# A change to a kernel

A Trainium2 kernel in Tile for eight cores. Each change is traced through the code before it is run; then its result is given, and at the end why.

## The inputs

From the reference program:

~~~python
D_MODEL = 1024
BATCH = 1
SEQ = 512
DEPTH = 1
HEAD_DIM = 64
N_MIX_HEADS = D_MODEL // HEAD_DIM
HEADS_PER_MIXER = N_MIX_HEADS // 4
GROUP_WIDTH = HEADS_PER_MIXER * HEAD_DIM
Q_BLOCK = 128
MOBA_BLOCK = 256
MOBA_TOPK = 3
MLA_Q_RANK = D_MODEL // 4
MLA_KV_RANK = D_MODEL // 8
MLA_NOPE = HEAD_DIM
MLA_ROPE = HEAD_DIM // 2
MLA_V = HEAD_DIM
ROPE_THETA = 10000.0
DILATED_BRANCHES = ((128, 1), (512, 4), (2048, 16))
SWA_WINDOW = 128
SWA_KV_HEADS = 2
SWA_KV_WIDTH = SWA_KV_HEADS * HEAD_DIM
D_FF = 4 * D_MODEL
EPS = 1e-6
NEG = -1e30
COL_WIDTHS = (GROUP_WIDTH, GROUP_WIDTH, GROUP_WIDTH,
              MLA_Q_RANK, MLA_KV_RANK, MLA_ROPE,
              GROUP_WIDTH, GROUP_WIDTH, GROUP_WIDTH,
              GROUP_WIDTH, SWA_KV_WIDTH, SWA_KV_WIDTH)
IN_COLS = sum(COL_WIDTHS)
kernel_name = "hybrid_parallel_moba_mla_dilated_swa"
_drawn_inputs = setup_float32
def setup_float32(seed: int = 0) -> dict:
    key = jax.random.key(0)
    ks = jax.random.split(key, 24)
    f = jnp.float32
    H = HEADS_PER_MIXER
    w = lambda k, shape, fan_in: jax.random.normal(k, shape, f) * (fan_in ** -0.5)
    g = lambda k, shape: 1.0 + 0.02 * jax.random.normal(k, shape, f)
    return {
        "x": jax.random.normal(ks[0], (BATCH, SEQ, D_MODEL), f),
        "attn_norm_g": g(ks[1], (DEPTH, D_MODEL)),
        "w_in": w(ks[2], (DEPTH, D_MODEL, IN_COLS), D_MODEL),
        "moba_q_g": g(ks[3], (DEPTH, HEAD_DIM)),
        "moba_k_g": g(ks[4], (DEPTH, HEAD_DIM)),
        "mla_qlat_g": g(ks[5], (DEPTH, MLA_Q_RANK)),
        "mla_kvlat_g": g(ks[6], (DEPTH, MLA_KV_RANK)),
        "mla_w_uq": w(ks[7], (DEPTH, MLA_Q_RANK, H * (MLA_NOPE + MLA_ROPE)), MLA_Q_RANK),
        "mla_w_ukv": w(ks[8], (DEPTH, MLA_KV_RANK, H * (MLA_NOPE + MLA_V)), MLA_KV_RANK),
        "mla_q_g": g(ks[9], (DEPTH, MLA_NOPE + MLA_ROPE)),
        "mla_k_g": g(ks[10], (DEPTH, MLA_NOPE + MLA_ROPE)),
        "dil_q_g": g(ks[11], (DEPTH, HEAD_DIM)),
        "dil_k_g": g(ks[12], (DEPTH, HEAD_DIM)),
        "swa_q_g": g(ks[13], (DEPTH, HEAD_DIM)),
        "swa_k_g": g(ks[14], (DEPTH, HEAD_DIM)),
        "swa_sinks": 0.5 * jax.random.normal(ks[15], (DEPTH, H), f),
        "group_out_g": g(ks[16], (DEPTH, 4, GROUP_WIDTH)),
        "w_o": w(ks[17], (DEPTH, D_MODEL, D_MODEL), D_MODEL),
        "mlp_norm_g": g(ks[18], (DEPTH, D_MODEL)),
        "w_up": w(ks[19], (DEPTH, D_MODEL, D_FF), D_MODEL),
        "w_down": w(ks[20], (DEPTH, D_FF, D_MODEL), D_FF),
    }
def setup_float32(seed=0):
    import zlib
    import numpy as np
    out = dict(_drawn_inputs(seed))
    spreads = {}
    factors = {'moba_q_g': 8.0,
     'moba_k_g': 8.0,
     'mla_qlat_g': 7.415,
     'mla_kvlat_g': 4.609,
     'mla_q_g': 6.94,
     'mla_k_g': 7.186,
     'dil_q_g': 8.0,
     'dil_k_g': 8.0,
     'swa_q_g': 8.0,
     'swa_k_g': 8.0,
     'swa_sinks': 8.0,
     'group_out_g': 3.773,
     'mlp_norm_g': 3.826}
    for name, (base, spread) in spreads.items():
        noise = np.random.default_rng([zlib.crc32(name.encode()), seed]).standard_normal(out[name].shape)
        drawn = base * np.exp(spread * noise) if base else spread * noise
        out[name] = __import__('jax').numpy.asarray(drawn.astype(out[name].dtype))
    for name, factor in factors.items():
        out[name] = (out[name] * factor).astype(out[name].dtype)
    return out
def setup_inputs():
    return {k: jnp.asarray(v).astype(jnp.bfloat16) for k, v in setup_float32(0).items()}
~~~

## The kernel

This version passes the check below.

~~~python
import numpy as np
import ml_dtypes
from contextlib import ExitStack
from concourse import mybir, bass
BF = mybir.dt.bfloat16
F16 = mybir.dt.float16
F32 = mybir.dt.float32
I32 = mybir.dt.int32
ACT = mybir.ActivationFunctionType
ALU = mybir.AluOpType
AXL = mybir.AxisListType
G8 = [list(range(8))]
EPS = 1e-6
NEG = -1e30
bf16 = ml_dtypes.bfloat16
def input_shard_spec():
    ab = ("core_a", "core_b")
    al = ("core_a", "core_b", "hbm")
    return {
        "mla_w_uq": (None, None, ab),
        "mla_w_ukv": (None, None, ab),
        "swa_sinks": (None, ab),
        "w_up": (None, None, al),
        "w_down": (None, al, None),
    }
def _consts():
    idx = np.arange(1, 13, dtype=np.float32).reshape(4, 3)
    slopes = np.exp2(-8.0 * idx / 12).astype(np.float32)
    i = np.arange(128)
    pos = np.arange(512).astype(np.float32)
    q, k = i[:, None], i[None, :]
    tri = np.where(k <= q, 0.0, NEG)
    prev = np.where(k > q, 0.0, NEG)
    dil = np.zeros((128, 512))
    for d in range(4):
        rel = q - k + d * 128
        c = ((rel <= 128) * 1 + (rel % 4 == 0) * 1 + (rel % 16 == 0) * 1) * (rel >= 0)
        dil[:, (3 - d) * 128:(4 - d) * 128] = np.where(c > 0, np.log(np.maximum(c, 1)), NEG)
    inv = 1.0 / (10000.0 ** (np.arange(0, 32, 2, dtype=np.float32) / 32))
    ang = pos[None, :] * inv[:, None]
    c, s = np.cos(ang), np.sin(ang)
    cs = np.concatenate([c, c, -s, s], 0).astype(np.float32)
    al = np.zeros((4, 9, 512), np.float32)
    ks = np.zeros((4, 6, 513), np.float32)
    qs = np.ones((4, 6, 512), np.float32)
    for h in range(4):
        for m in range(3):
            v = (slopes[h, m] * pos).astype(np.float32)
            for j in range(3):
                hi = v.astype(np.float16).astype(np.float32)
                al[h, m * 3 + j] = hi
                v = v - hi
        ks[h, 0:3, 0:512] = qs[h, 3:6] = al[h, 6:9]
        ks[h, 3:6, 512] = 1
    p = np.arange(128)
    g = (p[:, None] % 32 == p[None, :] % 32) * 1.0
    sel = np.zeros((128, 4, 64))
    for t in range(4):
        sel[p, t, t * 16 + p % 16] = 1
    dup = np.zeros((128, 128))
    for r in range(64):
        dup[64 + r, r % 32] = dup[64 + r, 32 + r % 32] = 1
    am = np.concatenate([prev, tri, dup[:, 0:64]], 1)
    bm = np.concatenate([tri, dil], 1)
    gl = np.concatenate([g, sel.reshape(128, 256)], 1)
    return (np.eye(128).astype(bf16), am.astype(bf16), bm.astype(bf16), gl.astype(bf16),
            cs, al[:, 0:6].astype(np.float16), ks.astype(np.float16), qs.astype(np.float16))
def kernel(tc, ins, outs):
    nc = tc.nc
    out = outs[0][0]
    id_d, am_d, bm_d, gl_d, cs_d, al_d, ks_d, qs_d = [
        nc.inline_tensor(a, name="kc%d" % i) for i, a in enumerate(_consts())]
    x = ins["x"][0]
    w_in = ins["w_in"][0].rearrange("(k p) c -> p k c", p=128)
    with ExitStack() as st_:
        st_.enter_context(tc.manual_schedule())
        sb = st_.enter_context(tc.sbuf_pool(name="sb", bufs=1))
        wk = st_.enter_context(tc.sbuf_pool(name="wk", bufs=2))
        ps = st_.enter_context(tc.psum_pool(name="ps", bufs=1))
        dma = nc.sync.dma_start
        pdma = nc.gpsimd.dma_start
        identt = sb.tile([128, 128], BF, name="ident")
        nc.scalar.dma_start(out=identt[:], in_=id_d[:, :])
        ident = identt[:]
        xb = sb.tile([128, 4, 1024], BF, name="xb")
        grA = sb.tile([8, 128], BF, name="grA")
        nc.scalar.dma_start(out=grA[:], in_=ins["attn_norm_g"][0].rearrange("(k p) -> k p", p=128))
        grK = sb.tile([3, 128], BF, name="grK")
        grR = sb.tile([3, 128], BF, name="grR")
        grM = sb.tile([2, 128], BF, name="grM")
        sk = sb.tile([65, 1], BF, name="sk")
        grL = sb.tile([16, 128], BF, name="grL")
        pdma(out=grK[0:1, :], in_=ins["mla_kvlat_g"][:, :])
        pdma(out=grK[1:3, :], in_=ins["mla_qlat_g"][0].rearrange("(k p) -> k p", p=128))
        for m, nm in enumerate(("moba", "dil", "swa")):
            pdma(out=grR[m:m + 1, 0:64], in_=ins[nm + "_q_g"][:, :])
            pdma(out=grR[m:m + 1, 64:128], in_=ins[nm + "_k_g"][:, :])
        pdma(out=grM[0:1, 0:96], in_=ins["mla_q_g"][:, :])
        pdma(out=grM[1:2, 0:96], in_=ins["mla_k_g"][:, :])
        wl = sb.tile([128, 8, 448], BF, name="wl")
        dma(out=wl[:, 0:4, 0:416], in_=w_in[:, 0:4, 768:1184])
        ones = sb.tile([128, 128], BF, name="ones")
        nc.vector.memset(ones[:], 1.0)
        ones = ones[:]
        pid = nc.partition_id()
        h = pid // 2
        b = pid % 2
        xo = sb.tile([64, 1024], BF, name="xo")
        dma(out=xo[:], in_=x.rearrange("(t r a) c -> r t a c", t=4, r=8)[bass.ds(pid, 1)][0])
        dma(out=wl[:, 4:8, 0:416], in_=w_in[:, 4:8, 768:1184])
        for i in range(4):
            dma(out=xb[:, i, :], in_=x[i * 128:(i + 1) * 128, :])
        nc.scalar.preload_act_table_set("natural_log_exp_and_others")
        epsc = sb.tile([128, 1], F32, name="epsc")
        nc.vector.memset(epsc[:], EPS)
        bd64 = sb.tile([128, 128], BF, name="bd64")
        nc.vector.memset(bd64[:], 0.0)
        nc.vector.memset(bd64[0:64, 0:64], 1 / 64)
        nc.vector.memset(bd64[64:128, 64:128], 1 / 64)
        ones96 = sb.tile([128, 128], BF, name="ones96")
        nc.vector.memset(ones96[:], 0.0)
        nc.vector.memset(ones96[0:96], 1.0)
        o96s = sb.tile([96, 128], BF, name="o96s")
        nc.vector.memset(o96s[:], 1 / 96)
        latSi = sb.tile([128, 4, 32], I32, name="latS")
        latS = latSi[:].bitcast(F16)
        nc.vector.memset(latSi[0:64, 3, :], 0)
        kT = [sb.tile([70, 513], F16, name="kT%d" % m) for m in range(2)]
        qT = [sb.tile([70, 512], F16, name="qT%d" % m) for m in range(2)]
        for m in range(2):
            nc.vector.memset(qT[m][64:67], 1.0)
        nc.vector.memset(kT[0][0:64, 512:513], 0.0)
        def gains(dst, n, *rows):
            pg_ = ps.tile([128, 16], BF, name="pgf", tag="st", bufs=1)
            o = 0
            for r, k in rows:
                nc.tensor.transpose(pg_[:, o:o + k], r, ident[0:k, 0:k])
                o += k
            nc.vector.tensor_copy(dst, pg_[:, 0:n])
        def dummies(n):
            pw = ps.tile([128, 512], F32, name="pw", tag="mm", bufs=3)
            for _ in range(n):
                nc.tensor.matmul(pw[:, 0:128], ones, ones, start=True, stop=True)
        gal = sb.tile([128, 11], F32, name="gal")
        ga, glt = gal[:, 0:8], gal[:, 8:11]
        xg = sb.tile([128, 8, 4, 128], F16, name="xg")
        rx = sb.tile([128, 4], F32, name="rx")
        def row_d3():
            d3s.clear()
            d3 = sb.tile([3, 512], BF, name="d3")
            nc.gpsimd.tensor_copy(d3[:].rearrange("p (t r a) -> p t r a", t=4, r=8), latAi[:].bitcast(BF)[0:3, :, 3, :].rearrange("p r (t a) -> p t r a", t=4))
            d3s.append(d3)
            return d3
        def row_rx(d3):
            prx = ps.tile([128, 4], F32, name="prx", tag="o", bufs=2)
            for i in range(4):
                nc.tensor.matmul(prx[:, i:i + 1], d3[:, i * 128:(i + 1) * 128], ones[0:3, 0:1], start=True, stop=True)
            lnx = sb.tile([128, 4], F32, name="lnx")
            nc.scalar.activation(lnx[:], prx[:], ACT.Ln)
            nc.scalar.activation(rx[:], lnx[:], ACT.Exp, scale=-0.5)
        e3 = sb.tile([3, 128], BF, name="e3")
        nc.vector.memset(e3[:], EPS)
        def x_T(i, tag="tp", bufs=2):
            tp = ps.tile([128, 8, 128], BF, name="tp", tag=tag, bufs=bufs)
            for k in range(8):
                nc.tensor.transpose(tp[:, k, :], xb[:, i, k * 128:(k + 1) * 128], ident)
            return tp
        def x_ev(i, tp, lo=0, hi=8):
            nc.vector.tensor_tensor(xg[:, lo:hi, i, :], tp[:, lo:hi, :], ga[:, lo:hi].unsqueeze(2).to_broadcast([128, hi - lo, 128]), ALU.mult)
        def x_ev_act(i, tp):
            for k in range(8):
                nc.scalar.activation(xg[:, k, i, :], tp[:, k, :], ACT.Copy, scale=ga[:, k:k + 1])
        xk = lambda k: xg[:, k].rearrange("p b c -> p (b c)")
        soi = sb.tile([128, 4, 66], I32, name="soi")
        so = soi[:].bitcast(BF)
        soq = soi[:].bitcast(F32)[:, :, 64:66]
        wo = sb.tile([128, 2, 4, 1024], BF, name="wo")
        wu = sb.tile([128, 8, 512], BF, name="wu")
        wd = sb.tile([128, 4, 1024], BF, name="wd")
        gls = sb.tile([128, 384], BF, name="gls")
        def late_loads():
            dma(out=gls[:], in_=gl_d[:, :])
            wod = ins["w_o"][0].rearrange("(m2 bb h d) c -> m2 bb d h c", m2=2, bb=2, h=4)
            for bb in range(2):
                for m2 in range(2):
                    dma(out=wo[m2 * 64:(m2 + 1) * 64, bb], in_=wod[m2, bb])
            dma(out=wu[:], in_=ins["w_up"][0].rearrange("(k p) c -> p k c", p=128))
            dma(out=wd[:], in_=ins["w_down"][0].rearrange("(k p) c -> p k c", p=128))
        def rsq(dst, src, bias=None):
            ln = wk.tile([128, 512], F32, name="ln")
            if bias is None:
                nc.scalar.activation(ln[:], src, ACT.Ln)
            else:
                nc.scalar.activation(ln[:], src, ACT.Ln, bias=bias)
            nc.scalar.activation(dst, ln[:], ACT.Exp, scale=-0.5)
        def qk_block(pqk, w, i):
            for k in range(8):
                nc.tensor.matmul(pqk[:, i * 128:(i + 1) * 128], w[:, k, :], xg[:, k, i, :], start=(k == 0), stop=(k == 7))
        def qk_pass(w, gq, gk, qT, kT, pqk=None):
            if pqk is None:
                pqk = ps.tile([128, 512], F32, name="pqk", tag="mm", bufs=3)
                for k in range(8):
                    nc.tensor.matmul(pqk[:], w[:, k, :], xk(k), start=(k == 0), stop=(k == 7))
                yield
            sqm = wk.tile([128, 512], BF, name="sq", tag="sq", bufs=3)
            nc.scalar.activation(sqm[:], pqk[:], ACT.Square)
            yield
            st = ps.tile([128, 512], F32, name="st", tag="st", bufs=1)
            nc.tensor.matmul(st[:], e3[:], d3s[0][:], start=True, stop=False)
            nc.tensor.matmul(st[:], bd64[:], sqm[:], start=False, stop=True)
            ri = wk.tile([128, 512], F32, name="rinv", tag="rinv")
            rsq(ri[:], st[:])
            yield
            nc.vector.scalar_tensor_tensor(kT[0:64, 0:512], pqk[64:128], gk, ri[64:128], ALU.mult, ALU.mult)
            nc.vector.scalar_tensor_tensor(qT[0:64], pqk[0:64], gq, ri[0:64], ALU.mult, ALU.mult)
            yield
        d3s = []
        def v_block(pv, wv, i):
            for k in range(8):
                nc.tensor.matmul(pv[:, i, :], xg[:, k, i, :], wv(k), start=(k == 0), stop=(k == 7))
        def v_rows(vt, wv):
            pv = ps.tile([128, 4, 64], F32, name="pv", tag="o", bufs=2)
            for i in range(4):
                v_block(pv, wv, i)
            v_ev(vt, pv)
        def v_ev(vt, pv):
            nc.vector.tensor_tensor(vt, pv[:], rx[:].unsqueeze(2).to_broadcast([128, 4, 64]), ALU.mult)
        def unit(m, t, qT, kT, vt, lo, mask, sink=False, rq=None):
            n = (t + 1 - lo) * 128
            e = n + sink
            S = ps.tile([128, 512], F32, name="S", tag="mm", bufs=3)
            qs = qT[:, t * 128:(t + 1) * 128]
            d = max(n - mask.shape[-1], 0)
            if d:
                nc.tensor.matmul(S[:, 0:d], qs, kT[:, lo * 128:lo * 128 + d], start=True, stop=True)
            nc.tensor.matmul(S[:, d:n], qs, kT[:, lo * 128 + d:(t + 1) * 128], start=True, stop=False)
            nc.tensor.matmul(S[:, d:n], ident, mask[:, mask.shape[-1] - (n - d):], start=False, stop=True)
            if sink:
                nc.tensor.matmul(S[:, n:e], qs, kT[:, 512:513], start=True, stop=True)
            yield
            nm = wk.tile([128, 1], F32, name="nm", bufs=4)
            nc.vector.tensor_reduce(nm[:], S[:, 0:e], AXL.X, ALU.max, negate=True)
            if rq is not None:
                nc.vector.tensor_tensor(nm[:], nm[:], rq[:, t:t + 1], ALU.mult)
            P = wk.tile([128, 512], BF, name="P", bufs=3)
            l = wk.tile([128, 1], F32, name="l", bufs=4)
            if rq is not None:
                nc.scalar.activation(P[:, 0:e], S[:, 0:e], ACT.Exp, bias=nm[:], scale=rq[:, t:t + 1], accum_out=l[:])
            else:
                nc.scalar.activation(P[:, 0:e], S[:, 0:e], ACT.Exp, bias=nm[:], accum_out=l[:])
            yield
            pt = ps.tile([128, 4, 128], BF, name="pt", tag="tp", bufs=2)
            nb = n // 128
            for j in range(nb):
                nc.tensor.transpose(pt[:, j, :], P[:, j * 128:(j + 1) * 128], ident)
            PT = wk.tile([128, 4, 128], BF, name="PT", bufs=3)
            nc.vector.tensor_copy(PT[:, 0:nb, :], pt[:, 0:nb, :])
            rl = wk.tile([128, 1], F32, name="rl", bufs=4)
            nc.vector.reciprocal(rl[:], l[:])
            yield
            po = ps.tile([128, 64], F32, name="po", tag="o", bufs=2)
            for j in range(nb):
                nc.tensor.matmul(po[:], PT[:, j, :], vt(lo + j), start=(j == 0), stop=(j == nb - 1))
            ov = so[:, t, m * 64:(m + 1) * 64]
            nc.scalar.activation(ov, po[:], ACT.Copy, scale=rl[:])
            yield
            j2 = wk.tile([128, 64], BF, name="j2")
            nc.vector.scalar_tensor_tensor(j2[:], ov, 1.0, ov, ALU.mult, ALU.mult, accum_out=soq[:, t, m:m + 1])
            yield
        def pipeline(units):
            live = []
            units = list(units)
            while units or live:
                if units:
                    live.insert(0, units.pop(0))
                for u in list(live):
                    if next(u, "end") == "end":
                        live.remove(u)
        def role_a():
            wq = sb.tile([128, 8, 128], BF, name="wqA")
            dma(out=wq[:, :, 0:64], in_=w_in[:, :, bass.ds(h * 64 + 1952, 64)])
            dma(out=wq[:, :, 64:128], in_=w_in[:, :, bass.ds((h // 2) * 64 + 2208, 64)])
            wuq = sb.tile([128, 2, 128], BF, name="wuq")
            dma(out=wuq[:, :, 0:96], in_=ins["mla_w_uq"][0].rearrange("(k p) c -> p k c", p=128))
            wukv = sb.tile([128, 128], BF, name="wukv")
            dma(out=wukv[:], in_=ins["mla_w_ukv"][0])
            cs = sb.tile([128, 512], F32, name="cs")
            dma(out=cs[64:128], in_=cs_d[:, :])
            am = sb.tile([128, 320], BF, name="am")
            wv = sb.tile([128, 8, 64], BF, name="wvA")
            dma(out=am[:], in_=am_d[:, :])
            dma(out=kT[0][64:70, :], in_=ks_d[bass.ds(h, 1)][0])
            dma(out=qT[0][64:70, :], in_=qs_d[bass.ds(h, 1)][0])
            dma(out=sk[64:65, :], in_=ins["swa_sinks"][0:1, :])
            nc.gpsimd.memset(wv[0:1, 0, 0:1], 0.0)
            dma(out=wv[:], in_=w_in[:, :, bass.ds((h // 2) * 64 + 2336, 64)])
            tri, prevtri, dup = am[:, 128:256], am[:, 0:256], am[:, 256:320]
            nc.gpsimd.tensor_copy(grM[:, 96:112], grM[:, 80:96])
            nc.gpsimd.tensor_copy(grM[:, 112:128], grM[:, 64:80])
            nc.gpsimd.tensor_copy(wuq[:, :, 96:112], wuq[:, :, 80:96])
            nc.gpsimd.tensor_copy(wuq[:, :, 112:128], wuq[:, :, 64:80])
            gr = sb.tile([128, 5], F32, name="gr")
            gains(gr[:], 5, (grM[:], 2), (grR[:], 3))
            gs = sb.tile([128, 2], F32, name="gsA")
            nc.gpsimd.tensor_scalar(gs[0:64, 1:2], gr[0:64, 4:5], 0.125, None, ALU.mult)
            nc.gpsimd.tensor_scalar(gs[:, 0:1], gr[:, 0:1], float(96 ** -0.5), None, ALU.mult)
            gk1 = sb.tile([128, 1], F32, name="gk1")
            nc.gpsimd.memset(gk1[64:128], 1.0)
            nc.gpsimd.tensor_copy(gk1[0:64], gr[0:64, 1:2])
            csg = sb.tile([128, 512], F32, name="csg")
            nc.gpsimd.tensor_copy(kT[0][64:65, 512:513], sk[64:65, :])
            pqk = ps.tile([128, 512], F32, name="pqk", tag="mm", bufs=3)
            nc.vector.tensor_scalar(csg[64:128], cs[64:128], gr[64:128, 1:2], None, ALU.mult)
            for i in range(4):
                qk_block(pqk, wq, i)
            lat = lambda c, lo=0, hi=128: latA[lo:hi, :, c, :].rearrange("p r (t a) -> p t r a", t=4)
            o4 = lambda ap: ap.rearrange("p (t r a) -> p t r a", t=4, r=8)
            kvn = sb.tile([128, 512], F16, name="kvn")
            sqk = wk.tile([128, 512], BF, name="sq", tag="sq", bufs=3)
            d3 = row_d3()
            nc.gpsimd.tensor_copy(o4(kvn[:]), lat(0))
            gate()
            late_loads()
            pn = ps.tile([128, 512], F32, name="pn", tag="mm", bufs=3)
            nc.tensor.matmul(o4(pn[0:64, :]), wukv[:, 0:64], lat(0), start=True, stop=True)
            pq = ps.tile([128, 512], F32, name="pq", tag="mm", bufs=3)
            for j in range(2):
                nc.tensor.matmul(o4(pq[:]), wuq[:, j, :], lat(1 + j), start=(j == 0), stop=(j == 1))
            krc = sb.tile([128, 512], F16, name="krc")
            nc.vector.tensor_tensor(o4(krc[64:128]), lat(3, 64), o4(csg[64:128]), ALU.mult)
            nc.vector.tensor_tensor(o4(sqk[64:96]), lat(3, 64, 96), lat(3, 64, 96), ALU.mult)
            nc.tensor.matmul(pn[64:128, :], dup[64:128, :], krc[64:128], start=True, stop=True)
            nc.scalar.activation(sqk[0:64], pn[0:64], ACT.Square)
            sqq = wk.tile([128, 512], BF, name="sq", tag="sq", bufs=3)
            nc.scalar.activation(sqq[:], pq[:], ACT.Square, scale=float(96 ** -0.5))
            st = ps.tile([128, 512], F32, name="st", tag="st", bufs=1)
            nc.tensor.matmul(st[:], o96s[0:96], sqk[0:96], start=True, stop=True)
            prq = ps.tile([128, 4], F32, name="prq", tag="o", bufs=2)
            for i in range(4):
                nc.tensor.matmul(prq[:, i:i + 1], sqq[:, i * 128:(i + 1) * 128], ones96[:, 0:1], start=True, stop=True)
            rk = wk.tile([128, 512], F32, name="rinv", tag="rinv")
            rsq(rk[:], st[:], bias=epsc[:])
            qTm = sb.tile([128, 512], F16, name="qTm")
            nc.vector.scalar_tensor_tensor(qTm[64:128], pq[64:128], gs[64:128, 0:1], cs[64:128], ALU.mult, ALU.mult)
            nc.vector.tensor_scalar(qTm[0:64], pq[0:64], gs[0:64, 0:1], None, ALU.mult)
            kTm = sb.tile([128, 512], F16, name="kTm")
            nc.vector.scalar_tensor_tensor(kTm[:], pn[:], gk1[:], rk[:], ALU.mult, ALU.mult)
            lnq = sb.tile([128, 4], F32, name="lnq")
            nc.scalar.activation(lnq[:], prq[:], ACT.Ln, bias=epsc[:])
            rq = sb.tile([128, 4], F32, name="rq")
            nc.scalar.activation(rq[:], lnq[:], ACT.Exp, scale=-0.5)
            qk = qk_pass(wq, gs[0:64, 1:2], gr[64:128, 4:5], qT[0], kT[0], pqk)
            vm = sb.tile([128, 4, 64], BF, name="vm")
            vt = sb.tile([128, 4, 64], BF, name="vtA")
            def v_mla():
                pvm = ps.tile([128, 4, 64], F32, name="pvm", tag="o", bufs=2)
                for i in range(4):
                    nc.tensor.matmul(pvm[:, i, :], kvn[:, i * 128:(i + 1) * 128], wukv[:, 64:128], start=True, stop=True)
                nc.scalar.activation(vm[:].rearrange("p i d -> p (i d)"), pvm[:].rearrange("p i d -> p (i d)"), ACT.Copy)
                next(qk)
                row_rx(d3)
                yield
            def v_swa():
                v_rows(vt[:], lambda k: wv[:, k])
                yield
            us = [unit(0, t, qTm, kTm, lambda j: vm[:, j, :], 0, tri, rq=rq) for t in range(4)]
            us += [unit(1, t, qT[0], kT[0], lambda j: vt[:, j, :], max(t - 1, 0), prevtri, sink=True) for t in range(4)]
            pipeline([us[0], v_mla(), us[1], qk, us[2], v_swa(), us[3]] + us[4:])
        def role_b():
            wq = [sb.tile([128, 8, 128], BF, name="wqB%d" % m) for m in range(2)]
            wv = sb.tile([128, 8, 2, 64], BF, name="wvB")
            bm = sb.tile([128, 640], BF, name="bm")
            for m, o in enumerate((0, 1184)):
                if m:
                    nc.gpsimd.memset(bm[0:1, 0:1], 0.0)
                    nc.gpsimd.memset(wq[1][0:1, 0, 0:1], 0.0)
                    dma(out=bm[:], in_=bm_d[:, :])
                dma(out=wq[m][:, :, 0:64], in_=w_in[:, :, bass.ds(h * 64 + o, 64)])
                dma(out=wq[m][:, :, 64:128], in_=w_in[:, :, bass.ds(h * 64 + o + 256, 64)])
                dma(out=kT[m][64:67, 0:512], in_=al_d[bass.ds(h, 1)][0][m * 3:m * 3 + 3, :])
                dma(out=wv[:, :, m, :], in_=w_in[:, :, bass.ds(h * 64 + o + 512, 64)])
            gr = sb.tile([128, 3], F32, name="grB")
            gains(gr[:], 3, (grR[:], 3))
            gs = sb.tile([64, 2], F32, name="gsB")
            nc.gpsimd.tensor_scalar(gs[:], gr[0:64, 0:2], 0.125, None, ALU.mult)
            vt = sb.tile([128, 2, 4, 64], BF, name="vtB")
            pqk = ps.tile([128, 512], F32, name="pqk", tag="mm", bufs=3)
            for i in range(4):
                qk_block(pqk, wq[0], i)
            qk = [qk_pass(wq[m], gs[:, m:m + 1], gr[64:128, m:m + 1], qT[m][0:67], kT[m][0:67, 0:512], None if m else pqk) for m in range(2)]
            d3 = row_d3()
            gate()
            late_loads()
            next(qk[0])
            row_rx(d3)
            next(qk[0])
            v_rows(vt[:, 0], lambda k: wv[:, k, 0, :])
            next(qk[0])
            next(qk[1])
            def v1():
                v_rows(vt[:, 1], lambda k: wv[:, k, 1, :])
                yield
            us = [unit(m, t, qT[m][0:67], kT[m][0:67, 0:512], lambda j, m=m: vt[:, m, j, :], 0, bm[:, 0:128] if m == 0 else bm[:, 128:640])
                  for m in range(2) for t in range(4)]
            pipeline([us[0], qk[1], us[1], us[2], v1(), us[3]] + us[4:])
        def gate():
            nc.gpsimd.tensor_copy(wo[0:1, 0, 0, 0:1], latA[0:1, 0, 0, 0:1])
            pdma(out=grL[0:8, :], in_=ins["mlp_norm_g"][0].rearrange("(k p) -> k p", p=128))
            gog = ins["group_out_g"][0].rearrange("(m2 bb) (h d) -> m2 bb h d", m2=2, h=4)
            for m2 in range(2):
                for bb in range(2):
                    pdma(out=grL[8 + bb * 4:12 + bb * 4, m2 * 64:(m2 + 1) * 64], in_=gog[m2, bb])
        r1i = sb.tile([128, 4, 66], I32, name="r1i")
        r1 = r1i[:].bitcast(BF)
        latAi = sb.tile([128, 8, 4, 32], I32, name="latA")
        latA = latAi[:].bitcast(F16)
        ev = [sb.tile([128, 8, 4, 64], BF, name="ev%d" % j) for j in range(2)]
        r3 = [sb.tile([128, 1024], BF, name="r3_%d" % t) for t in range(4)]
        fa = sb.tile([128, 4, 1024], BF, name="fa")
        with tc.collective(replica_groups=G8, shared_outs=[latAi[:], r1i[:], ev[0][:], ev[1][:], fa[:]] + [r[:] for r in r3], sems=9) as cc:
            S_ = list(cc.sems)
            dummies(22)
            gains(gal[:], 11, (grA[:], 8), (grK[:], 3))
            pxo = ps.tile([128, 8, 64], BF, name="pxo", tag="tp", bufs=2)
            for k in range(8):
                nc.tensor.transpose(pxo[:, k, :], xo[:, k * 128:(k + 1) * 128], ident[0:64, 0:64])
            dummies(9)
            cpw = lambda kk: [nc.vector.tensor_copy(wl[:, kk * 4:kk * 4 + 4, o:o + 16], wl[:, kk * 4:kk * 4 + 4, i:i + 16]) for o, i in ((416, 400), (432, 384))]
            cpw(0)
            xgo = sb.tile([128, 8, 64], F16, name="xgo")
            for k in (0, 4):
                nc.vector.tensor_tensor(xgo[:, k:k + 4], pxo[:, k:k + 4], ga[:, k:k + 4].unsqueeze(2).to_broadcast([128, 4, 64]), ALU.mult)
            junk = wk.tile([128, 1024], BF, name="junk")
            sso = sb.tile([64, 1], F32, name="sso")
            nc.scalar.activation(junk[0:64], xo[:], ACT.Square, accum_out=sso[:])
            lno = sb.tile([64, 1], F32, name="lno")
            nc.scalar.activation(lno[:], sso[:], ACT.Ln, bias=epsc[0:64], scale=1.0 / 1024)
            rxo = sb.tile([64, 3], F32, name="rxo")
            nc.scalar.activation(rxo[:, 2:3], lno[:], ACT.Exp, scale=-0.5)
            ms = sb.tile([64, 2], F32, name="ms")
            m3 = sb.tile([64, 3], BF, name="m3")
            nc.vector.tensor_scalar(ms[:, 0:1], sso[:], 1.0 / 1024, EPS, ALU.mult, ALU.add)
            nc.vector.tensor_copy(m3[:, 0:1], ms[:, 0:1])
            cpw(1)
            nc.vector.tensor_tensor(ms[:, 1:2], ms[:, 0:1], m3[:, 0:1], ALU.subtract)
            nc.vector.tensor_copy(m3[:, 1:2], ms[:, 1:2])
            for j in range(2):
                nc.vector.scalar_tensor_tensor(rxo[:, j:j + 1], rxo[:, 2:3], 1.0 / (128 << j), rxo[:, 2:3], ALU.mult, ALU.mult)
            nc.vector.tensor_tensor(m3[:, 2:3], ms[:, 1:2], m3[:, 1:2], ALU.subtract)
            dl = sb.tile([64, 3, 64], F16, name="dl")
            nc.vector.tensor_scalar(dl[:, 2, :], ident[0:64, 0:64], rxo[:, 2:3], None, ALU.mult)
            plat = ps.tile([64, 448], F32, name="plat", tag="mm", bufs=3)
            for k in range(8):
                if k == 4:
                    dummies(4)
                nc.tensor.matmul(plat[:], xgo[:, k, :], wl[:, k, :], start=(k == 0), stop=(k == 7))
            tp0 = x_T(0)
            tp1 = x_T(1)
            latr = sb.tile([64, 448], F16, name="latr")
            nc.vector.tensor_copy(latr[:, 256:448], plat[:, 256:448])
            nc.vector.tensor_copy(latr[:, 0:256], plat[:, 0:256])
            ssl = sb.tile([64, 2], F32, name="ssl")
            jl = sb.tile([64, 384], BF, name="jl")
            nc.scalar.activation(jl[:, 256:384], latr[:, 256:384], ACT.Square, accum_out=ssl[:, 0:1])
            nc.vector.scalar_tensor_tensor(jl[:, 0:256], latr[:, 0:256], 1.0, latr[:, 0:256], ALU.mult, ALU.mult, accum_out=ssl[:, 1:2])
            lnl = sb.tile([64, 2], F32, name="lnl")
            for j in range(2):
                nc.scalar.activation(lnl[:, j:j + 1], ssl[:, j:j + 1], ACT.Ln, bias=epsc[0:64], scale=rxo[:, j:j + 1])
            rl_ = sb.tile([64, 2], F32, name="rl_")
            nc.scalar.activation(rl_[:], lnl[:], ACT.Exp, scale=-0.5)
            plt = ps.tile([128, 4, 64], F32, name="plt", tag="o", bufs=2)
            nc.tensor.matmul(plt[0:3, 3, :], m3[:], ident[0:64, 0:64], start=True, stop=True)
            nc.tensor.matmul(plt[64:128, 3, :], latr[:, 384:448], dl[:, 2, :], start=True, stop=True)
            dummies(8)
            x_ev(0, tp0, 0, 4)
            for j in range(2):
                nc.vector.tensor_scalar(dl[:, j, :], ident[0:64, 0:64], rl_[:, j:j + 1], rxo[:, 2:3], ALU.mult, ALU.mult)
            nc.tensor.matmul(plt[:, 0, :], latr[:, 256:384], dl[:, 0, :], start=True, stop=True)
            for j in range(2):
                nc.tensor.matmul(plt[:, 1 + j, :], latr[:, j * 128:(j + 1) * 128], dl[:, 1, :], start=True, stop=True)
            nc.scalar.activation(latSi[:].bitcast(BF)[0:3, 3, :], plt[0:3, 3, :], ACT.Copy)
            nc.scalar.activation(latS[64:128, 3, :], plt[64:128, 3, :], ACT.Copy)
            nc.vector.tensor_tensor(latS[:, 0:3, :], plt[:, 0:3, :], glt.unsqueeze(2).to_broadcast([128, 3, 64]), ALU.mult)
            tp2 = x_T(2, "mm", 3)
            inc = cc.remote_dma_broadcast_einops(latAi[:].rearrange("p r k c -> p r (k c)"), latSi[:].rearrange("p k c -> p (k c)"), remote_sem=S_[8], repeat="R p f -> S p R f")
            cc.wait_inc(S_[8], inc, acquire=[latAi[:]])
            x_ev(0, tp0, 4, 8)
            x_ev_act(2, tp2)
            tp3 = x_T(3)
            x_ev(1, tp1)
            x_ev(3, tp3)
            with tc.If(b == 0) as cmp:
                role_a()
            with cmp.Else():
                role_b()
            identf = sb.tile([128, 128], F32, name="identf")
            nc.gpsimd.tensor_copy(identf[:], ident)
            gsumf = sb.tile([128, 128], F32, name="gsumf")
            nc.gpsimd.tensor_copy(gsumf[:], gls[:, 0:128])
            gl = sb.tile([128, 16], F32, name="gl")
            gains(gl[:], 16, (grL[:], 16))
            sel = gls[:, 128:384].rearrange("p (t c) -> p t c", t=4)
            pxo = ps.tile([128, 8, 64], BF, name="pxo", tag="tp", bufs=2)
            for k in range(8):
                nc.tensor.transpose(pxo[:, k, :], xo[:, k * 128:(k + 1) * 128], ident[0:64, 0:64])
            xoT = sb.tile([128, 8, 64], BF, name="xoT")
            nc.vector.tensor_copy(xoT[:], pxo[:])
            inc = cc.remote_dma_broadcast_einops(r1i[:], soi[:], remote_sem=S_[0], rearrange="R (S a) t f -> S (R a) t f")
            cc.wait_inc(S_[0], inc, acquire=[r1i[:]])
            sq1 = sb.tile([128, 8], F32, name="sq1")
            nc.vector.tensor_copy(sq1[:].rearrange("p (t m) -> p t m", t=4), r1i[:].bitcast(F32)[:, :, 64:66])
            pg = ps.tile([128, 8], F32, name="pg", tag="st", bufs=1)
            nc.tensor.matmul(pg[:], gsumf[:], sq1[:], start=True, stop=True)
            lg = sb.tile([128, 8], F32, name="lg")
            nc.scalar.activation(lg[:], pg[:], ACT.Ln, bias=epsc[:], scale=1.0 / 256)
            rg = sb.tile([128, 8], F32, name="rg")
            nc.scalar.activation(rg[:], lg[:], ACT.Exp, scale=-0.5)
            dg = sb.tile([128, 8, 128], BF, name="dg")
            pot = ps.tile([128, 4, 128], F32, name="pot", tag="mm", bufs=3)
            for j in range(8):
                t, m2 = j // 2, j % 2
                if j % 4 == 3:
                    nc.scalar.activation(dg[:, j, :], ident, ACT.Copy, scale=rg[:, j:j + 1])
                else:
                    (nc.gpsimd if j % 4 == 2 else nc.vector).tensor_scalar(dg[:, j, :], ident, rg[:, j:j + 1], None, ALU.mult)
                nc.tensor.matmul(pot[m2 * 64:(m2 + 1) * 64, t, :], r1[:, t, m2 * 64:(m2 + 1) * 64], dg[:, j, :], start=True, stop=True)
            oT = sb.tile([128, 2, 4, 64], BF, name="oT")
            for bb in range(2):
                nc.vector.tensor_tensor(
                    oT[:, bb].rearrange("p h (t a) -> p t h a", t=4),
                    pot[:].rearrange("p t (h b a) -> p b t h a", h=4, b=2)[:, 1 - bb],
                    gl[:, 8 + bb * 4:12 + bb * 4].unsqueeze(1).unsqueeze(3).to_broadcast([128, 4, 4, 16]), ALU.mult)
            py = ps.tile([128, 8, 64], F32, name="py", tag="mm", bufs=3)
            xmT = sb.tile([128, 8, 64], F32, name="xmT")
            xs = [sb.tile([128, 4, 64], BF, name="xs%d" % j) for j in range(2)]
            for j in range(2):
                for f in range(j * 4, j * 4 + 4):
                    for bb in range(2):
                        for hh in range(4):
                            nc.tensor.matmul(py[:, f, :], wo[:, bb, hh, f * 128:(f + 1) * 128], oT[:, bb, hh], start=(bb + hh == 0), stop=(bb + hh == 4))
                fs = slice(j * 4, j * 4 + 4)
                nc.vector.tensor_tensor(xmT[:, fs, :], py[:, fs, :], xoT[:, fs, :], ALU.add)
                nc.vector.tensor_tensor(xs[j][:], xmT[:, fs, :], gl[:, j * 4:j * 4 + 4].unsqueeze(2).to_broadcast([128, 4, 64]), ALU.mult)
                inc = cc.remote_dma_broadcast_einops(ev[j][:].rearrange("p r k c -> p r (k c)"), xs[j][:].rearrange("p k c -> p (k c)"), remote_sem=S_[1 + j], repeat="R p f -> S p R f")
                cc.wait_inc(S_[1 + j], inc, acquire=[ev[j][:]])
            uT = sb.tile([128, 4, 512], BF, name="uT")
            tags = (("mm", 3), ("mm", 3), ("o", 2), ("o", 2))
            pus = [ps.tile([128, 512], F32, name="pu%d" % f, tag=tags[f][0], bufs=tags[f][1]) for f in range(4)]
            for kk in range(2):
                for f in range(4):
                    for k in range(kk * 4, kk * 4 + 4):
                        nc.tensor.matmul(pus[f][:].rearrange("p (r c) -> p r c", r=8), wu[:, k, f * 128:(f + 1) * 128], ev[k // 4][:, :, k % 4, :], start=(k == 0), stop=(k == 7))
            for f in range(4):
                ur = wk.tile([128, 512], BF, name="ur")
                nc.scalar.activation(ur[:].rearrange("p (t r a) -> p t r a", t=4, r=8), pus[f][:].rearrange("p (r t a) -> p t r a", r=8, t=4), ACT.Relu)
                nc.vector.tensor_tensor(uT[:, f, :], ur[:], ur[:], ALU.mult)
            sqx = sb.tile([128, 8, 64], BF, name="sqx")
            nc.scalar.activation(sqx[:].rearrange("p k c -> p (k c)"), xmT[:].rearrange("p k c -> p (k c)"), ACT.Square)
            pss = ps.tile([64, 1], F32, name="pss", tag="st", bufs=1)
            for k in range(8):
                nc.tensor.matmul(pss[:], sqx[:, k, :], ones[:, 0:1], start=(k == 0), stop=(k == 7))
            r2 = sb.tile([64, 1], F32, name="r2")
            nc.vector.tensor_scalar(r2[:], pss[:], 1.0 / 1024, EPS, ALU.mult, ALU.add)
            nc.vector.reciprocal(r2[:], r2[:])
            xm = sb.tile([64, 2, 512], F32, name="xm")
            for j in range(2):
                pxm = ps.tile([64, 4, 128], F32, name="pxm", tag="tp", bufs=2)
                for k in range(4):
                    nc.tensor.transpose(pxm[:, k, :], xmT[:, j * 4 + k, :], identf[:])
                nc.scalar.activation(xm[:, j, :], pxm[:].rearrange("p k c -> p (k c)"), ACT.Copy)
            pf = [ps.tile([64, 512], F32, name="pf%d" % j, tag="o", bufs=2) for j in range(2)]
            for t in range(4):
                part = wk.tile([128, 1024], BF, name="part", bufs=4)
                for hf in range(2):
                    pd = ps.tile([128, 512], F32, name="pd", tag="mm", bufs=3)
                    for f in range(4):
                        nc.tensor.matmul(pd[:], uT[:, f, t * 128:(t + 1) * 128], wd[:, f, hf * 512:(hf + 1) * 512], start=(f == 0), stop=(f == 3))
                    if hf == 0:
                        nc.vector.tensor_copy(part[:, 0:512], pd[:])
                    else:
                        nc.scalar.activation(part[:, 512:1024], pd[:], ACT.Copy)
                inc = cc.remote_dma_broadcast_einops(r3[t][:], part[:], remote_sem=S_[3 + t], rearrange="R (S a) c -> S (R a) c")
                cc.wait_inc(S_[3 + t], inc, acquire=[r3[t][:]])
            for t in range(4):
                for hf in range(2):
                    nc.tensor.matmul(pf[hf][:], sel[:, t, :], r3[t][:, hf * 512:(hf + 1) * 512], start=(t == 0), stop=(t == 3))
            fo = sb.tile([64, 1024], BF, name="fo")
            for hf in range(2):
                nc.vector.scalar_tensor_tensor(fo[:, hf * 512:(hf + 1) * 512], pf[hf][:], r2[:], xm[:, hf, :], ALU.mult, ALU.add)
            inc = cc.remote_dma_broadcast_einops(fa[:], fo[:], remote_sem=S_[7], repeat="R (t a) c -> S (R a) t c", sizes={"t": 4})
            cc.wait_inc(S_[7], inc, acquire=[fa[:]])
            for t in range(4):
                dma(out=out[t * 128:(t + 1) * 128, :], in_=fa[:, t, :])
~~~

## The check

Each version is built for the chip and then run in the instruction-level simulator with its race detector on. The run must end, and the outputs must be finite and agree with the reference within bounds. A version can fail by a data race, a semaphore race, a deadlock, NaN or inf, wrong values, a read of memory that it has not written, or a refusal by the build. The simulator fills memory that was never written with NaN and refuses most reads of bytes that still belong to an earlier tile. Tile gives a tile its slot at its first write; tiles of one tag take their slots in the order in which the code first writes them, while other ready work may be reordered; a deadlock over slots is found when the kernel is built.

## Change 1, to the kernel above

~~~diff
--- before.py
+++ after.py
@@ -90,13 +90,13 @@
         grM = sb.tile([2, 128], BF, name="grM")
         sk = sb.tile([65, 1], BF, name="sk")
         grL = sb.tile([16, 128], BF, name="grL")
+        pdma(out=grM[0:1, 0:96], in_=ins["mla_q_g"][:, :])
+        pdma(out=grM[1:2, 0:96], in_=ins["mla_k_g"][:, :])
         pdma(out=grK[0:1, :], in_=ins["mla_kvlat_g"][:, :])
         pdma(out=grK[1:3, :], in_=ins["mla_qlat_g"][0].rearrange("(k p) -> k p", p=128))
         for m, nm in enumerate(("moba", "dil", "swa")):
             pdma(out=grR[m:m + 1, 0:64], in_=ins[nm + "_q_g"][:, :])
             pdma(out=grR[m:m + 1, 64:128], in_=ins[nm + "_k_g"][:, :])
-        pdma(out=grM[0:1, 0:96], in_=ins["mla_q_g"][:, :])
-        pdma(out=grM[1:2, 0:96], in_=ins["mla_k_g"][:, :])
         wl = sb.tile([128, 8, 448], BF, name="wl")
         dma(out=wl[:, 0:4, 0:416], in_=w_in[:, 0:4, 768:1184])
         ones = sb.tile([128, 128], BF, name="ones")
@@ -199,9 +199,10 @@
         def qk_pass(w, gq, gk, qT, kT, pqk=None):
             if pqk is None:
                 pqk = ps.tile([128, 512], F32, name="pqk", tag="mm", bufs=3)
-                for k in range(8):
-                    nc.tensor.matmul(pqk[:], w[:, k, :], xk(k), start=(k == 0), stop=(k == 7))
-                yield
+                for i in range(4):
+                    qk_block(pqk, w, i)
+                    if i % 2:
+                        yield
             sqm = wk.tile([128, 512], BF, name="sq", tag="sq", bufs=3)
             nc.scalar.activation(sqm[:], pqk[:], ACT.Square)
             yield
@@ -212,6 +213,7 @@
             rsq(ri[:], st[:])
             yield
             nc.vector.scalar_tensor_tensor(kT[0:64, 0:512], pqk[64:128], gk, ri[64:128], ALU.mult, ALU.mult)
+            yield
             nc.vector.scalar_tensor_tensor(qT[0:64], pqk[0:64], gq, ri[0:64], ALU.mult, ALU.mult)
             yield
         d3s = []
@@ -295,23 +297,13 @@
             nc.gpsimd.memset(wv[0:1, 0, 0:1], 0.0)
             dma(out=wv[:], in_=w_in[:, :, bass.ds((h // 2) * 64 + 2336, 64)])
             tri, prevtri, dup = am[:, 128:256], am[:, 0:256], am[:, 256:320]
-            nc.gpsimd.tensor_copy(grM[:, 96:112], grM[:, 80:96])
-            nc.gpsimd.tensor_copy(grM[:, 112:128], grM[:, 64:80])
             nc.gpsimd.tensor_copy(wuq[:, :, 96:112], wuq[:, :, 80:96])
             nc.gpsimd.tensor_copy(wuq[:, :, 112:128], wuq[:, :, 64:80])
-            gr = sb.tile([128, 5], F32, name="gr")
-            gains(gr[:], 5, (grM[:], 2), (grR[:], 3))
-            gs = sb.tile([128, 2], F32, name="gsA")
-            nc.gpsimd.tensor_scalar(gs[0:64, 1:2], gr[0:64, 4:5], 0.125, None, ALU.mult)
-            nc.gpsimd.tensor_scalar(gs[:, 0:1], gr[:, 0:1], float(96 ** -0.5), None, ALU.mult)
-            gk1 = sb.tile([128, 1], F32, name="gk1")
-            nc.gpsimd.memset(gk1[64:128], 1.0)
-            nc.gpsimd.tensor_copy(gk1[0:64], gr[0:64, 1:2])
+            nc.gpsimd.tensor_copy(kT[0][64:65, 512:513], sk[64:65, :])
             csg = sb.tile([128, 512], F32, name="csg")
-            nc.gpsimd.tensor_copy(kT[0][64:65, 512:513], sk[64:65, :])
             pqk = ps.tile([128, 512], F32, name="pqk", tag="mm", bufs=3)
             nc.vector.tensor_scalar(csg[64:128], cs[64:128], gr[64:128, 1:2], None, ALU.mult)
-            for i in range(4):
+            for i in range(3):
                 qk_block(pqk, wq, i)
             lat = lambda c, lo=0, hi=128: latA[lo:hi, :, c, :].rearrange("p r (t a) -> p t r a", t=4)
             o4 = lambda ap: ap.rearrange("p (t r a) -> p t r a", t=4, r=8)
@@ -330,42 +322,40 @@
             nc.vector.tensor_tensor(o4(krc[64:128]), lat(3, 64), o4(csg[64:128]), ALU.mult)
             nc.vector.tensor_tensor(o4(sqk[64:96]), lat(3, 64, 96), lat(3, 64, 96), ALU.mult)
             nc.tensor.matmul(pn[64:128, :], dup[64:128, :], krc[64:128], start=True, stop=True)
-            nc.scalar.activation(sqk[0:64], pn[0:64], ACT.Square)
+            qk_block(pqk, wq, 3)
+            qk = qk_pass(wq, gs[0:64, 3:4], gr[64:128, 4:5], qT[0], kT[0], pqk)
             sqq = wk.tile([128, 512], BF, name="sq", tag="sq", bufs=3)
             nc.scalar.activation(sqq[:], pq[:], ACT.Square, scale=float(96 ** -0.5))
-            st = ps.tile([128, 512], F32, name="st", tag="st", bufs=1)
-            nc.tensor.matmul(st[:], o96s[0:96], sqk[0:96], start=True, stop=True)
+            nc.scalar.activation(sqk[0:64], pn[0:64], ACT.Square)
+            next(qk)
             prq = ps.tile([128, 4], F32, name="prq", tag="o", bufs=2)
             for i in range(4):
                 nc.tensor.matmul(prq[:, i:i + 1], sqq[:, i * 128:(i + 1) * 128], ones96[:, 0:1], start=True, stop=True)
+            st = ps.tile([128, 512], F32, name="st", tag="tp", bufs=2)
+            nc.tensor.matmul(st[:], o96s[0:96], sqk[0:96], start=True, stop=True)
             rk = wk.tile([128, 512], F32, name="rinv", tag="rinv")
             rsq(rk[:], st[:], bias=epsc[:])
-            qTm = sb.tile([128, 512], F16, name="qTm")
-            nc.vector.scalar_tensor_tensor(qTm[64:128], pq[64:128], gs[64:128, 0:1], cs[64:128], ALU.mult, ALU.mult)
-            nc.vector.tensor_scalar(qTm[0:64], pq[0:64], gs[0:64, 0:1], None, ALU.mult)
-            kTm = sb.tile([128, 512], F16, name="kTm")
-            nc.vector.scalar_tensor_tensor(kTm[:], pn[:], gk1[:], rk[:], ALU.mult, ALU.mult)
             lnq = sb.tile([128, 4], F32, name="lnq")
             nc.scalar.activation(lnq[:], prq[:], ACT.Ln, bias=epsc[:])
             rq = sb.tile([128, 4], F32, name="rq")
             nc.scalar.activation(rq[:], lnq[:], ACT.Exp, scale=-0.5)
-            qk = qk_pass(wq, gs[0:64, 1:2], gr[64:128, 4:5], qT[0], kT[0], pqk)
+            row_rx(d3)
+            next(qk)
+            vt = sb.tile([128, 4, 64], BF, name="vtA")
+            qTm = sb.tile([128, 512], F16, name="qTm")
+            nc.vector.scalar_tensor_tensor(qTm[64:128], pq[64:128], gs[64:128, 0:1], cs[64:128], ALU.mult, ALU.mult)
+            nc.vector.tensor_scalar(qTm[0:64], pq[0:64], gs[0:64, 0:1], None, ALU.mult)
             vm = sb.tile([128, 4, 64], BF, name="vm")
-            vt = sb.tile([128, 4, 64], BF, name="vtA")
-            def v_mla():
-                pvm = ps.tile([128, 4, 64], F32, name="pvm", tag="o", bufs=2)
-                for i in range(4):
-                    nc.tensor.matmul(pvm[:, i, :], kvn[:, i * 128:(i + 1) * 128], wukv[:, 64:128], start=True, stop=True)
-                nc.scalar.activation(vm[:].rearrange("p i d -> p (i d)"), pvm[:].rearrange("p i d -> p (i d)"), ACT.Copy)
-                next(qk)
-                row_rx(d3)
-                yield
-            def v_swa():
-                v_rows(vt[:], lambda k: wv[:, k])
-                yield
+            pvm = ps.tile([128, 4, 64], F32, name="pvm", tag="o", bufs=2)
+            for i in range(4):
+                nc.tensor.matmul(pvm[:, i, :], kvn[:, i * 128:(i + 1) * 128], wukv[:, 64:128], start=True, stop=True)
+            nc.vector.tensor_copy(vm[:], pvm[:])
+            kTm = sb.tile([128, 512], F16, name="kTm")
+            nc.vector.scalar_tensor_tensor(kTm[:], pn[:], gk1[:], rk[:], ALU.mult, ALU.mult)
+            v_rows(vt[:], lambda k: wv[:, k])
             us = [unit(0, t, qTm, kTm, lambda j: vm[:, j, :], 0, tri, rq=rq) for t in range(4)]
             us += [unit(1, t, qT[0], kT[0], lambda j: vt[:, j, :], max(t - 1, 0), prevtri, sink=True) for t in range(4)]
-            pipeline([us[0], v_mla(), us[1], qk, us[2], v_swa(), us[3]] + us[4:])
+            pipeline([us[0], us[1], qk] + us[2:])
         def role_b():
             wq = [sb.tile([128, 8, 128], BF, name="wqB%d" % m) for m in range(2)]
             wv = sb.tile([128, 8, 2, 64], BF, name="wvB")
@@ -379,15 +369,11 @@
                 dma(out=wq[m][:, :, 64:128], in_=w_in[:, :, bass.ds(h * 64 + o + 256, 64)])
                 dma(out=kT[m][64:67, 0:512], in_=al_d[bass.ds(h, 1)][0][m * 3:m * 3 + 3, :])
                 dma(out=wv[:, :, m, :], in_=w_in[:, :, bass.ds(h * 64 + o + 512, 64)])
-            gr = sb.tile([128, 3], F32, name="grB")
-            gains(gr[:], 3, (grR[:], 3))
-            gs = sb.tile([64, 2], F32, name="gsB")
-            nc.gpsimd.tensor_scalar(gs[:], gr[0:64, 0:2], 0.125, None, ALU.mult)
             vt = sb.tile([128, 2, 4, 64], BF, name="vtB")
             pqk = ps.tile([128, 512], F32, name="pqk", tag="mm", bufs=3)
             for i in range(4):
                 qk_block(pqk, wq[0], i)
-            qk = [qk_pass(wq[m], gs[:, m:m + 1], gr[64:128, m:m + 1], qT[m][0:67], kT[m][0:67, 0:512], None if m else pqk) for m in range(2)]
+            qk = [qk_pass(wq[m], gs[0:64, 1 + m:2 + m], gr[64:128, 2 + m:3 + m], qT[m][0:67], kT[m][0:67, 0:512], None if m else pqk) for m in range(2)]
             d3 = row_d3()
             gate()
             late_loads()
@@ -396,7 +382,7 @@
             next(qk[0])
             v_rows(vt[:, 0], lambda k: wv[:, k, 0, :])
             next(qk[0])
-            next(qk[1])
+            next(qk[0])
             def v1():
                 v_rows(vt[:, 1], lambda k: wv[:, k, 1, :])
                 yield
@@ -471,8 +457,18 @@
             plt = ps.tile([128, 4, 64], F32, name="plt", tag="o", bufs=2)
             nc.tensor.matmul(plt[0:3, 3, :], m3[:], ident[0:64, 0:64], start=True, stop=True)
             nc.tensor.matmul(plt[64:128, 3, :], latr[:, 384:448], dl[:, 2, :], start=True, stop=True)
+            nc.gpsimd.tensor_copy(grM[:, 96:112], grM[:, 80:96])
+            nc.gpsimd.tensor_copy(grM[:, 112:128], grM[:, 64:80])
+            gr = sb.tile([128, 5], F32, name="gr")
             dummies(8)
             x_ev(0, tp0, 0, 4)
+            gains(gr[:], 5, (grM[:], 2), (grR[:], 3))
+            gs = sb.tile([128, 4], F32, name="gs")
+            nc.gpsimd.tensor_scalar(gs[:, 0:1], gr[:, 0:1], float(96 ** -0.5), None, ALU.mult)
+            nc.gpsimd.tensor_scalar(gs[0:64, 1:4], gr[0:64, 2:5], 0.125, None, ALU.mult)
+            gk1 = sb.tile([128, 1], F32, name="gk1")
+            nc.gpsimd.memset(gk1[64:128], 1.0)
+            nc.gpsimd.tensor_copy(gk1[0:64], gr[0:64, 1:2])
             for j in range(2):
                 nc.vector.tensor_scalar(dl[:, j, :], ident[0:64, 0:64], rl_[:, j:j + 1], rxo[:, 2:3], ALU.mult, ALU.mult)
             nc.tensor.matmul(plt[:, 0, :], latr[:, 256:384], dl[:, 0, :], start=True, stop=True)
@@ -486,6 +482,7 @@
             cc.wait_inc(S_[8], inc, acquire=[latAi[:]])
             x_ev(0, tp0, 4, 8)
             x_ev_act(2, tp2)
+            dummies(8)
             tp3 = x_T(3)
             x_ev(1, tp1)
             x_ev(3, tp3)
~~~

### Trace

1. Hunks in order.
   - The `grM` loads move ahead of `grK`/`grR` on the gpsimd queue.
   - `qk_pass` without a given `pqk` now runs `qk_block` four times, with a yield after i=1 and another after i=3.
   - `qk_pass` gains a yield between the `kT` write and the `qT` write.
   - `role_a` loses its own `gr`, `gs`, `gk1` and `grM` copies. The fourth `qk_block` is deferred, `st` moves to tag "tp", `qk` is advanced twice before the pipeline, and `v_mla`/`v_swa` become straight code.
   - `role_b` loses its `gr`/`gs`, indexes the shared ones, and swaps `next(qk[1])` for another `next(qk[0])`.
   - The main body gains the `grM` copies, `gains(gr)`, `gs` [128,4], `gk1` and a `dummies(8)` before `tp3`.

2. Are the shared gains right, and written before use? `gains(gr[:], 5, (grM[:], 2), (grR[:], 3))` gives column 0 = mla q, 1 = mla k, 2 = moba, 3 = dil, 4 = swa. `gs[0:64, 1:4]` takes `gr[0:64, 2:5]`, so `gs` columns 1, 2, 3 are moba, dil, swa.
   - `role_a` uses `gs[0:64, 3:4]` with `gr[64:128, 4:5]`, which is swa.
   - `role_b` uses `1 + m` and `2 + m`, which are moba and dil.

   The `grM` copies fill columns 96 to 127 before the transpose, and the pdma loads fill 0 to 95. All of these names are bound in `kernel` before the roles are called, and neither role assigns them now. The gpsimd operands are all in SBUF; `pg_` is evacuated by `nc.vector.tensor_copy`, as the Trainium skill's PSUM page requires, since GpSimd cannot touch PSUM. The indices agree.

3. Can the added main-body tiles run out of slots? `pgf` uses tag "st" with one slot. Its previous user, the `gal` gains, was read by a vector copy long before. `dummies(8)` opens a `pw` on "mm" while `tp2` has had its readers issued by `x_ev_act(2, tp2)`. `plat` was already read into `latr`, so three slots suffice. `tp3` takes the slot of `tp0`, whose last reader `x_ev(0, tp0, 4, 8)` precedes it. Nothing blocks here.

4. `role_a` slots. "mm" holds `pqk`, `pn` and `pq`, and the deferred `qk_block(pqk, wq, 3)` writes the already held `pqk`. `st` on "tp" needs `tp1` or `tp3` released, and both `x_ev` calls come before the If. Tag "o" gives `prq`, `prx`, `pvm`, `pv`: `prq` is read by `lnq` before `pvm`, and `prx` by `lnx` before `pv`. "sq" holds `sqk`, `sqq` and `sqm`, three of three; "rinv" holds `rk` and `ri`, two of two. `pn` and `pq` have their last readers before the pipeline, so S of units 0 and 1 have two slots while `pqk` waits for its last read.

5. `role_a` generator count. After two calls (Square, then st with rsq), `qk` has the kT step, the qT step and the end left. The pipeline list is `[us[0], us[1], qk] + us[2:]`. `qk` enters at trip 3 and writes `kT[0]`; trip 4 writes `qT[0]`. The first swa unit, `us[4]`, is sixth in the list and enters at trip 6. Both writes precede it in code, so the extra yield does no harm on this side. `vm`, `vt`, `kTm` and `qTm` are written before the pipeline starts.

6. `role_b`, m=0. `qk[0]` has a given `pqk`, so its steps are Square, st, kT, qT. Four `next(qk[0])` calls are now printed, so `kT[0]` and `qT[0]` are both written before unit 0. The extra call replaces `next(qk[1])`, so `qk[1]` enters the pipeline with no step done.

7. `role_b`, m=1: does `qk[1]` finish before the first m=1 unit? Its steps are now blocks 0 and 1; blocks 2 and 3; Square; st; kT; qT. The list is `[us[0], qk[1], us[1], us[2], v1(), us[3]] + us[4:]`. One entry joins per trip by `live.insert(0, units.pop(0))`, so the newest runs first in each trip.
   - Trip 1: us0.
   - Trip 2: `qk[1]` blocks 0 and 1.
   - Trip 3: us1 enters; `qk[1]` blocks 2 and 3.
   - Trip 4: us2 enters; Square.
   - Trip 5: v1 enters; st and rsq.
   - Trip 6: us3 enters; the `kT[1]` write.
   - Trip 7: us4 enters at position 0; the `qT[1]` write is due, but later in the same trip.

8. What does us4 do in its first step? `us[4]` is `unit(1, 0, qT[1][0:67], ...)`. With t=0, n=128 and a mask of width 512, d=0, so it issues `nc.tensor.matmul(S[:, d:n], qs, kT[:, ...])` with `qs = qT[:, 0:128]`, rows 0 to 66. Rows 64 to 66 come from `nc.vector.memset(qT[m][64:67], 1.0)`. Rows 0 to 63 have one writer in `role_b`: `nc.vector.scalar_tensor_tensor(qT[0:64], ...)` of `qk[1]`, which is emitted after this matmul in trip 7. `for u in list(live)` visits us4 first and `qk[1]` behind us3, us2 and us1.

9. Does dependency tracking rescue it? Dependencies come from the traced order: the read comes first, so the later write becomes a write after a read and waits for the matmul. No earlier writer exists to wait on. In the version before, `qk[1]` had its matmuls done ahead, ran Square in trip 2, st in trip 3, and both kT and qT in trip 4, three trips before us4. The two added yields and the dropped `next(qk[1])` push qT to trip 7, one position too late. us5 enters at trip 8 and is fine.

10. Could a slot deadlock be met earlier in `role_b`? In trip 4 the "mm" slots hold the `qk[1]` pqk, S of us1 and S of us2. In trip 7 they hold pqk, S of us3 and S of us4. That is three each time, with us1's and us2's S already read. No cycle appears, so the build should get through.

11. Weighing. The gain sharing and the `role_a` reorder hold. On every core with b=1, the first dilated unit reads 64 rows of `qT[1]` that nothing has written, whatever the schedule. The simulator keeps NaN there, so the same fault could instead be reported as NaN in S; the direct name is a read of unwritten memory. The forecast is a failure by that read.

Verdict before the run: it reads memory that it has not written, or goes out of bounds (chance of passing: 3 in 100).

### Result

The version read memory that it had not written, or went out of bounds.

~~~text
concourse.bass_interp.WorkerFailure: Worker process crashed during simulation: 2 (exit code 1), 4 (exit code 1), 6 (exit code 1), 8 (exit code 1)
Worker 2 raised RuntimeError: Attempt to read data for sbuf tensor qT1_160 (id: 25) accessed memory that's partially uninitialized
(The other workers' errors are in this exception's `raised`, and on stderr.)
~~~

## Trying a fix

Steps 7 and 8 of the trace found this fault. The message's `qT1_160` is `qT[1]`, unwritten in rows 0 to 63. Workers 2, 4, 6 and 8 are likely the `b = 1` cores, counted from one. Restoring `next(qk[1])` advances the `qT[1]` write to trip 6.

~~~diff
--- before.py
+++ after.py
@@ -384,4 +384,5 @@
             next(qk[0])
             next(qk[0])
+            next(qk[1])
             def v1():
                 v_rows(vt[:, 1], lambda k: wv[:, k, 1, :])
~~~

Blocks 0 and 1 of `qk[1]` now precede the pipeline, so kT falls in trip 5 and qT in trip 6, while `us[4]` enters in trip 7. Tag "mm" still holds at most three live tiles: `pqk` and two S. `role_a` writes `qT[0]` in trip 4, before `us[4]` in trip 6. The remaining risk is a hidden fault in the reordered `role_a` or in the shared gains, which recount as sound. Chance of passing: 91 in 100.

The patched version passed the check.

The run confirms that the fault is closed and that no second fault was hidden behind it; the patched version was not run on a chip. The patch cures the order by restoring one dropped line. It gives up starting `qk[1]` inside the pipeline: blocks 0 and 1 now precede unit 0. Removing the added yield between the `kT` and `qT` writes would also put the `qT[1]` write in trip 6, but the fourth `next(qk[0])` would have to go with it: `qk[0]` would then have three steps, and a fourth bare `next` would raise `StopIteration` (not run).

## Why change 1 failed

The deciding rule comes from the code and the language: dependencies follow traced order, so a write traced after a read waits for that read and cannot feed it. In the passing kernel `next(qk[1])` ahead of the same list, with fewer yields, kept the write three trips ahead of its first reader. A chip would be harmed too: the scores would use stale SBUF bytes (not run).

The trace in hindsight. The forecast was right. Steps 7 and 8 decided it, and they hold. Step 9's earlier trips 2, 3 and 4 hold as well, since the dropped `next` and the two yields add three. The result settles step 11's doubt between a refused read and NaN in S: the read was refused. It also agrees with step 10 that the build gets through. The pass of the patched version agrees with steps 2 to 5, which found the shared gains and the `role_a` reorder sound.

To carry over. When a change adds yields to a generator or drops an advance before a hand-ordered pipeline, recount the trip of its last write against the trip, and the place within that trip, where the first consumer enters.
